# A change to a kernel

A Trainium2 kernel in Tile for eight cores. Each change is traced through the code before it is run; then its result is given, and at the end why.

## The inputs

From the reference program:

~~~python
D_MODEL = 1024
BATCH = 1
SEQ = 1024
DEPTH = 1
N_META = 16
CHUNK = 64
GDN_HEADS = 8
GDN_DK = 128
GDN_DV = 128
RET_HEADS = 8
RET_DK = 128
RET_DV = 128
CONV_K = 4
D_FF = 2816
ROPE_BASE = 10000.0
EPS = 1e-6
GDN_QK = GDN_HEADS * GDN_DK
GDN_V = GDN_HEADS * GDN_DV
GDN_CONV = 2 * GDN_QK + GDN_V
RET_QK = RET_HEADS * RET_DK
RET_V = RET_HEADS * RET_DV
PROJ_SIZES = (GDN_CONV, GDN_V, GDN_HEADS, GDN_HEADS, RET_QK, RET_QK, RET_V, RET_V, D_MODEL, D_MODEL)
D_PROJ = sum(PROJ_SIZES)
kernel_name = "hybrid_gdn_retention_macaron_layer"
_drawn_inputs = setup_float32
def setup_float32(seed: int = 0) -> dict:
    key = jax.random.key(0)
    ks = jax.random.split(key, 20)
    f32 = jnp.float32
    nrm = lambda k, shape, scale: jax.random.normal(k, shape, f32) * scale
    gain = lambda k, shape: 1.0 + 0.02 * jax.random.normal(k, shape, f32)
    dt = jnp.exp(jax.random.uniform(ks[8], (DEPTH, GDN_HEADS), f32, math.log(1e-3), math.log(1e-1)))
    return {
        "x": nrm(ks[0], (BATCH, SEQ, D_MODEL), 1.0),
        "meta_tokens": nrm(ks[1], (N_META, D_MODEL), 1.0),
        "ffn1_norm": gain(ks[2], (DEPTH, D_MODEL)),
        "ffn1_w_in": nrm(ks[3], (DEPTH, D_MODEL, 2 * D_FF), D_MODEL ** -0.5),
        "ffn1_w_out": nrm(ks[4], (DEPTH, D_FF, D_MODEL), D_FF ** -0.5),
        "mix_norm": gain(ks[5], (DEPTH, D_MODEL)),
        "w_in": nrm(ks[6], (DEPTH, D_MODEL, D_PROJ), D_MODEL ** -0.5),
        "gdn_conv_w": nrm(ks[7], (DEPTH, CONV_K, GDN_CONV), CONV_K ** -0.5),
        "gdn_a_log": jnp.log(jax.random.uniform(ks[9], (DEPTH, GDN_HEADS), f32, 1.0, 16.0)),
        "gdn_dt_bias": dt + jnp.log(-jnp.expm1(-dt)),
        "gdn_out_norm": gain(ks[10], (DEPTH, GDN_DV)),
        "ret_out_norm": gain(ks[11], (DEPTH, RET_V)),
        "w_branch_gdn": nrm(ks[12], (DEPTH, GDN_V, D_MODEL), GDN_V ** -0.5),
        "w_branch_ret": nrm(ks[13], (DEPTH, RET_V, D_MODEL), RET_V ** -0.5),
        "w_out": nrm(ks[14], (DEPTH, D_MODEL, D_MODEL), D_MODEL ** -0.5),
        "ffn2_norm": gain(ks[15], (DEPTH, D_MODEL)),
        "ffn2_w_in": nrm(ks[16], (DEPTH, D_MODEL, 2 * D_FF), D_MODEL ** -0.5),
        "ffn2_w_out": nrm(ks[17], (DEPTH, D_FF, D_MODEL), D_FF ** -0.5),
        "final_norm": gain(ks[18], (D_MODEL,)),
    }
def setup_float32(seed=0):
    import zlib
    import numpy as np
    out = dict(_drawn_inputs(seed))
    spreads = {}
    factors = {'ffn1_norm': 5.529,
     'mix_norm': 3.383,
     'gdn_out_norm': 27.853,
     'ret_out_norm': 30.308,
     'ffn2_norm': 21.386,
     'final_norm': 8.453}
    for name, (base, spread) in spreads.items():
        noise = np.random.default_rng([zlib.crc32(name.encode()), seed]).standard_normal(out[name].shape)
        drawn = base * np.exp(spread * noise) if base else spread * noise
        out[name] = __import__('jax').numpy.asarray(drawn.astype(out[name].dtype))
    for name, factor in factors.items():
        out[name] = (out[name] * factor).astype(out[name].dtype)
    return out
def setup_inputs():
    return {k: jnp.asarray(v).astype(jnp.bfloat16) for k, v in setup_float32(0).items()}
~~~

## The kernel

This version passes the check below. Parts that the changes do not touch are left out, as marked.

~~~python
from contextlib import ExitStack
import numpy as np
import ml_dtypes
import concourse.bass as bass
from concourse import mybir
from concourse.libnrt import ArmIdentity
from concourse.replica_groups import get_dma_mask_from_physical
BF = mybir.dt.bfloat16
F32 = mybir.dt.float32
AF = mybir.ActivationFunctionType
ALU = mybir.AluOpType
P = 128
EPS = 1e-6
# ... lines 14 to 16 left out
NPOS = 1152
PAD = 112
MEND = 93856
EARLY = 65536
# ... lines 21 to 32 left out
def bf(a):
    return np.asarray(a, dtype=np.float32).astype(ml_dtypes.bfloat16)
def const_blocks():
    i = np.arange(P)
    eye = np.eye(P, dtype=np.float32)
    rot = np.zeros((P, P), np.float32)
    rot[i[1::2], i[0::2]] = -1.0
# ... lines 40 to 46 stand in the diff
        hi = (i // b) % 2
        levels.append(((blk[:, None] == blk[None, :]) & (hi[:, None] == 1) & (hi[None, :] == 0)).astype(np.float32))
    up1 = levels[0].T.copy()
# ... lines 50 to 55 stand in the diff
    ang = np.repeat(inv, 2)[:, None] * j[None, :]
    cos, sin = np.cos(ang), np.sin(ang)
    out = np.zeros((8, P, 4, NPOS), np.float64)
    for h in range(8):
        lg = np.log1p(-(2.0 ** (-5.0 - h)))
        up = np.exp(lg * (j - 520.0))
        dn = np.exp(-lg * (j - 520.0)) * P**-0.5
        for n, t in enumerate((cos * up, sin * up, cos * dn, sin * dn)):
            out[h, :, n, PAD:] = t
    return bf(out.reshape(8 * P, 4 * NPOS))
def kernel(tc, ins, outs):
    with tc.manual_schedule():
        build(tc, ins, outs)
def build(tc, ins, outs):
    nc = tc.nc
    V, S, G, T = nc.vector, nc.scalar, nc.gpsimd, nc.tensor
    out = outs[0]
    def mm(o, lhsT, rhs, st, sp):
        T.matmul(o, lhsT=lhsT, rhs=rhs, start=st, stop=sp)
    def dma(o, i):
        nc.sync.dma_start(out=o, in_=i)
    def sdma(o, i):
        nc.scalar.dma_start(out=o, in_=i)
    def tt(o, a, b, op):
        V.tensor_tensor(out=o, in0=a, in1=b, op=op)
    eye_np, cb_np, cf_np = const_blocks()
    eye_d = nc.inline_tensor(eye_np)
# ... lines 83 to 88 stand in the diff
    tmp = es.enter_context(tc.sbuf_pool(name="tmp", bufs=2))
    ps = es.enter_context(tc.psum_pool(name="ps", bufs=7))
    psS = es.enter_context(tc.psum_pool(name="psS", bufs=1))
    def bank(shape, dt=F32):
        return ps.tile(shape, dt, name="bank", tag="bank")
    def reg(start):
        pos = [start]
        def al(name, shape, dt=BF, at=None):
            n = int(np.prod(shape[1:])) * (2 if dt == BF else 4)
            n = (n + 31) // 32 * 32
            o = pos[0] if at is None else at
            t = arena.tile(shape, dt, name=name, offset=o)
            if at is None:
                pos[0] += n
            al.at[name] = o
            return t
        al.pos = pos
        al.at = {}
        return al
# ... lines 108 to 110 left out
    eye = eyet[:]
    ones, rotm, mle, hgt, hge, eye2, nup1, nlo1 = (cb[:, n, :] for n in range(8))
    nlvl = [None] + [cb[:, 8 + n, :] for n in range(6)]
    eyef, trif = cf[:, 0, :], cf[:, 1, :]
# ... lines 115 to 119 left out
    tga = keep.tile([P, 16, P], BF, name="tga")
    ysA = keep.tile([P, 8, P], BF, name="ysA")
    ysB = keep.tile([P, 8, P], BF, name="ysB")
    yrA = keep.tile([P, 8, P], BF, name="yrA")
    yrB = keep.tile([P, 8, P], BF, name="yrB")
# ... lines 125 to 129 left out
    gnw, rnw = vec[:, 24:25], vec[:, 25:26]
    eps = keep.tile([P, 1], F32, name="eps")
    eps4 = keep.tile([P, 1], F32, name="eps4")
# ... lines 133 to 150 left out
    WHO = Gr.at["wh"]
# ... lines 152 to 194 left out
        for c0, off in cols:
# ... lines 196 to 200 left out
    V.scalar_tensor_tensor(out=sq1, in0=xin[:, 1, :], scalar=1.0, in1=xin[:, 1, :], op0=ALU.mult, op1=ALU.mult, accum_out=xss[:, 1:2])
# ... lines 202 to 205 left out
    V.tensor_scalar(out=xms[:], in0=xmt[:], scalar1=xss[0:4, 2:3], scalar2=None, op0=ALU.mult)
    for s in range(2):
        V.tensor_scalar(out=xsc[:, s, :], in0=xin[:, s, :], scalar1=xss[:, s : s + 1], scalar2=None, op0=ALU.mult)
# ... lines 209 to 211 left out
    for k in range(8):
        ks = slice(k * P, (k + 1) * P)
        pt = bank([P, 260], BF)
# ... lines 215 to 240 left out
    cm = tc.collective(replica_groups=GROUPS, shared_outs=[rv[:], nall[:], yrA[:], yrB[:]], sems=6)
    cc = es.enter_context(cm)
    s_pair, s_ag, s_ya, s_yb, s_o0, s_o1 = cc.sems
    for arm in tc.SwitchCoreId([mybir.EngineType.Pool], n=128):
        pa, mask = route(arm, (arm.logical % 8) ^ 1)
        cc.remote_dma(rv[:].rearrange("p k f -> p (k f)"), send[:].rearrange("p k f -> p (k f)"), remote_sem=s_pair, pid=pa.pnc, routing_id=pa.rid, dma_engine_mask=mask)
    cc.wait_inc(s_pair, 16, acquire=[rv[:]])
# ... lines 248 to 252 left out
    class Norm:
# ... lines 254 to 257 left out
        def feed(self, k):
            row = self.src[:, k, 0 : self.n]
            sq = tmp.tile([P, self.n], BF, name="sq", tag="sq", bufs=3)
# ... lines 261 to 263 left out
            self.wait.append((k, sq))
        def reduce(self):
            k, sq = self.wait.pop(0)
# ... lines 267 to 298 left out
    inc = cc.remote_dma_broadcast_einops(nall[:], n2T[:].rearrange("p k f -> p (k f)"), remote_sem=s_ag, repeat="R p f -> S p R f")
# ... lines 300 to 303 left out
    S.activation(sml[:, 2:3], sml[:, 0:1], AF.Exp)
    S.preload_act_table_set("silu_and_others")
    C9 = [P, 9, P]
    M = reg(0)
    kT, vT = (M(f"cT{n}", [P, NPOS]) for n in (1, 2))
    D2 = M("D2", C9)
    rqr = M("rqr", [P, 2, NPOS])
    rkt = M("rkt", C9)
    scT = M("scT", C9)
    Sr = M("Sr", [P, 8, P])
    rvt = M("rvt", C9)
    D1 = M("D1", C9)
# ... lines 316 to 318 left out
    qT = M("cT0", [P, NPOS])
    QK = M("QK", C9)
    assert M.pos[0] >= 32768
    zr = M("zr", [P, 9, 256])
    X = M("X", C9)
    Y = M("Y", C9)
# ... lines 325 to 328 left out
    yb = M("yb", [P, 8, P])
    ba = M("ba", [P, 2, 9], F32)
    sm = M("sm", [P, 24, 9], F32)
    assert M.pos[0] <= EARLY, M.pos
    E = reg(EARLY)
    raw = E("raw", [P, 3, 1044])
    diag = E("diag", [P, 12, P])
# ... lines 336 to 341 stand in the diff
    for t in (kT, vT, qT):
        G.memset(t[:, 0:PAD], 0.0)
# ... lines 344 to 349 stand in the diff
    def gate(w, pg, e, d):
        for k in range(8):
            mm(pg[:, e, :], w[:, k, d * P : d * P + P], n2T[:, k, 0:P], k == 0, k == 7)
    for q in range(2):
        pg = bank([P, 4, P])
        for e in range(4):
            gate(wgb, pg, e, 4 * q + e)
        S.activation(tga[:, 8 + 4 * q : 12 + 4 * q, :], pg[:], AF.Tanh, scale=0.5)
    cc.wait_inc(s_ag, inc, acquire=[nall[:]])
    Bx = reg(MEND)
    wbr = Bx("wbr", [P, 8, 1024])
    dma(wbr[:], ins["w_branch_ret"][0].rearrange("(k p) f -> p k f", p=P))
    V.tensor_copy(nmt[:, :, PAD:].rearrange("p k (r t) -> p k r t", t=2), nal[:, :, :, 128:130].rearrange("p r k t -> p k r t"))
    def proj(col, dst, base, part):
        if part < 2:
            pp = bank([P, 4, P])
            for k in range(8):
                mm(pp[:], wh[:, k, col : col + P], nal[:, 4 * part : 4 * part + 4, k, 0:P], k == 0, k == 7)
            j0 = base + 16 + 512 * part
            src, o = pp[:].rearrange("p a b -> p (a b)"), dst[:, j0 : j0 + 512]
        else:
            pp = bank([P, 16])
            for k in range(8):
                mm(pp[:], wh[:, k, col : col + P], nmt[:, k, PAD:], k == 0, k == 7)
            src, o = pp[:], dst[:, base : base + 16]
        def evac(eng):
            if eng is S:
                S.copy(o, src)
            else:
                V.tensor_copy(o, src)
        return evac
    def conv(n):
        for j0, w in ((0, 16), (16, 512), (528, 512)):
            pc = bank([P, w])
            for i in range(4):
# ... lines 385 to 390 stand in the diff
            lw = nmt[:, k, :] if c == 0 else nal[:, c - 1, k, 0:P]
            mm(pz[:], lw, wh[:, k, 640:1026], k == 0, k == 7)
        V.tensor_copy(ba[:, :, c], pz[:, 0:2])
        if c > 0:
            S.activation(zr[:, c, :], pz[:, 2:258], AF.Silu)
        jk = tmp.tile([P, P], BF, name="jk", tag="jk")
        S.activation(jk[:], pz[:, 258:386], AF.Copy, scale=1.0 / P, accum_out=rmn[:, c : c + 1])
# ... lines 398 to 404 stand in the diff
        return sqt
    def colsum(sqt, o):
        pq = bank([P, 9])
        for c in range(9):
            mm(pq[:, c : c + 1], sqt[:, c * P : c * P + P], ones[:, 0:1], True, True)
        V.tensor_copy(sc(o), pq[:])
    for part in (2, 0, 1):
        proj(128, raw[:, 1, :], 4, part)(V)
    zpass(1)
    zpass(2)
    conv(1)
    for c in (3, 4):
        zpass(c)
    ksq = colsq(kT, V)
    for c in (5, 6, 7, 8):
        zpass(c)
    S.preload_act_table_set("natural_log_exp_and_others")
    colsum(ksq, L)
    zpass(0)
    evv = [proj(256, raw[:, 2, :], 4, 2), proj(256, raw[:, 2, :], 4, 0)]
    V.tensor_scalar(out=sc(S0), in0=ba[:, 0, :], scalar1=-1.0, scalar2=None, op0=ALU.mult)
    V.tensor_scalar(out=sc(S1), in0=ba[:, 1, :], scalar1=sml[:, 1:2], scalar2=None, op0=ALU.add)
    s01, s23, v01 = sm[:, S0 : S1 + 1, :], sm[:, S2 : S3 + 1, :], sm[:, V0 : V1 + 1, :]
    V.scalar_tensor_tensor(out=s23, in0=s01, scalar=-1.0, in1=s01, op0=ALU.mult, op1=ALU.min)
    S.activation(sc(L), sc(L), AF.Ln, bias=eps[:])
    S.activation(s23, s23, AF.Exp)
    S.activation(s23, s23, AF.Ln, bias=1.0)
    V.scalar_tensor_tensor(out=v01, in0=s01, scalar=0.0, in1=s23, op0=ALU.max, op1=ALU.add)
    V.tensor_scalar(out=sc(GG), in0=sc(V1), scalar1=sml[:, 2:3], scalar2=-1.0, op0=ALU.mult, op1=ALU.mult)
    V.tensor_scalar(out=sc(L), in0=sc(L), scalar1=-0.5, scalar2=None, op0=ALU.mult)
    S.activation(sc(BETA), sc(V0), AF.Exp, scale=-1.0)
    evv[0](S)
    evv[1](S)
# ... lines 438 to 467 stand in the diff
            kc = kT[:, (c0 + e) * P : (c0 + e + 1) * P]
            mm(pgm[:, e, :], kc, kc, True, True)
        for e in range(3):
            c = c0 + e
            V.scalar_tensor_tensor(out=Am[:, c, :], in0=pgm[:, e, :], scalar=sm[:, BETA, c : c + 1], in1=D1[:, c, :], op0=ALU.mult, op1=ALU.mult)
    def umat(c0):
        pu = bank([P, 3, P], BF)
        for e in range(3):
            T.transpose(pu[:, e, :], Am[:, c0 + e, :], eye)
        cs = slice(c0, c0 + 3)
        S.copy(Um[:, cs, :], pu[:])
        tt(X[:, cs, :], pu[:], b3(nup1, 3), ALU.mult)
# ... lines 480 to 489 stand in the diff
    amat(0)
    ymat(0)
    amat(3)
    ymat(3)
    umat(0)
# ... lines 495 to 501 left out
    tt(X[:], X[:], b3(eye, 9), ALU.add)
    evq = [proj(512, rqk[:, 1, :], PAD, 2)]
    ev1(S)
    evq[0](V)
# ... lines 506 to 512 stand in the diff
    evq[1](S)
    tt(sc(KW), sc(KW), sc(BETA), ALU.mult)
    for c in range(8):
        G.tensor_scalar(out=EI[:, c, :], in0=eye, scalar1=sm[:, EGL, c : c + 1], scalar2=None, op0=ALU.mult)
    def bcn(n, c0, w):
        return sm[:, n, c0 : c0 + w].unsqueeze(2).to_broadcast([P, w, P])
    def ktok(c0, w):
        pk = bank([P, w, P], BF)
        for e in range(w):
            T.transpose(pk[:, e, :], kT[:, (c0 + e) * P : (c0 + e + 1) * P], eye)
        tt(vk[:, c0 : c0 + w, P:], pk[:], bcn(KW, c0, w), ALU.mult)
        tt(kd[:, c0 : c0 + w, :], pk[:], bcn(KD, c0, w), ALU.mult)
    def vtok(c0, w):
        pk = bank([P, w, P], BF)
        for e in range(w):
            T.transpose(pk[:, e, :], vT[:, (c0 + e) * P : (c0 + e + 1) * P], eye)
        tt(vk[:, c0 : c0 + w, 0:P], pk[:], bcn(BETA, c0, w), ALU.mult)
    def qkm(c0):
        pqk = bank([P, 4, P])
        for e in range(4):
            c = c0 + e
            mm(pqk[:, e, :], kT[:, c * P : c * P + P], qT[:, c * P : c * P + P], True, True)
        tt(QK[:, c0 : c0 + 4, :], pqk[:], D2[:, c0 : c0 + 4, :], ALU.mult)
    rparts = ((0, 512), (512, 1024), (1024, 1152))
    rab = {}
    def rmul(n, i):
        c0, c1 = rparts[i]
        w = c1 - c0
        bb = tmp.tile([P, 512], BF, name="rb", tag="rb", bufs=6)
        tt(bb[:, 0:w], rqk[:, n, c0:c1], tab[:, 2 * n + 1, c0:c1], ALU.mult)
        G.tensor_tensor(out=rqk[:, n, c0:c1], in0=rqk[:, n, c0:c1], in1=tab[:, 2 * n, c0:c1], op=ALU.mult)
        rab[n, i] = bb
    def rrot(n, i):
        c0, c1 = rparts[i]
# ... lines 547 to 555 stand in the diff
            c = c0 + e
            T.transpose(pt[:, e, :], rqr[:, 1, c * P : c * P + P], eye)
        S.copy(rkt[:, c0 : c0 + 3, :], pt[:])
    def rsc(c0):
        psc = bank([P, 4, P])
        for e in range(4):
            c = c0 + e
            mm(psc[:, e, :], rqr[:, 1, c * P : c * P + P], rqr[:, 0, c * P : c * P + P], True, True)
        tt(scT[:, c0 : c0 + 4, :], psc[:], b3(mle, 4), ALU.mult)
# ... lines 565 to 574 stand in the diff
    def rout(c0):
        po = rpo[c0] = bank([P, 4, P])
        for e in range(4):
            c = c0 + e
            mm(po[:, e, :], rqr[:, 0, c * P : c * P + P], Sr[:, c - 1, :], True, False)
            mm(po[:, e, :], scT[:, c, :], rvt[:, c, :], False, True)
    def rstat(c0):
        po = rpo[c0]
        for e in range(4):
            jk = tmp.tile([P, P], BF, name="jk", tag="jk")
            S.activation(jk[:], po[:, e, :], AF.Square, accum_out=rvar[:, c0 - 1 + e : c0 + e])
# ... lines 586 to 599 stand in the diff
    def pj(col, dst, base, part):
        return lambda: proj(col, dst, base, part)(S)
    raw0, rk_, rq_ = raw[:, 0, :], rqk[:, 1, :], rqk[:, 0, :]
    qs = []
    def qsq():
# ... lines 605 to 623 stand in the diff
        b = 1 << li
        Q = Qb[li % 3]
        def half(t, h, c0, n):
            return t[:, c0 : c0 + n, :].rearrange("p c (g h w) -> p c g h w", h=2, w=b)[:, :, :, h, :]
        def half1(t, h, c):
            return t[:, c, :].rearrange("p (g h w) -> p g h w", h=2, w=b)[:, :, h, :]
        msk = nlvl[li].rearrange("p (g h w) -> p g h w", h=2, w=b)[:, :, 0, :]
        grp = ((0, 5), (5, 4))
        for c0, n in grp:
            pQ = bank([P, n, 64])
            for e in range(n):
                mm(pQ[:, e, :], Um[:, c0 + e, :], half1(Y, 0, c0 + e), True, True)
            tt(half(Q, 0, c0, n), pQ[:].rearrange("p c (g w) -> p c g w", w=b), msk.unsqueeze(1).to_broadcast([P, n, 64 // b, b]), ALU.mult)
        fill.pop()()
# ... lines 638 to 667 stand in the diff
    MT = M("MT", C9, at=M.at["D1"])
    Sg = M("Sg", C9, at=M.at["Y"])
    vn = M("vn", [P, 8, P], at=M.at["Um"])
    ya = M("ya", [P, 8, P], at=M.at["X"])
    oA = M("oA", [P, 8, P], F32, at=M.at["Qb0"])
    sps = [None]
    def uwc(c0, n):
        pw = bank([P, n, 256])
        for e in range(n):
            mm(pw[:, e, :], X[:, c0 + e, :], vk[:, c0 + e, :], True, True)
        S.copy(uw[:, c0 : c0 + n, :], pw[:])
    def mtc(c0, n):
        pm = bank([P, n, P])
        for e in range(n):
            mm(pm[:, e, :], uw[:, c0 + e, P:], kd[:, c0 + e, :], True, True)
        tt(MT[:, c0 : c0 + n, :], EI[:, c0 : c0 + n, :], pm[:], ALU.subtract)
    def wtc(c0):
        pt = bank([P, 4, P])
        for e in range(4):
            mm(pt[:, e, :], vk[:, c0 + e, P:], X[:, c0 + e, :], True, True)
        S.copy(wT[:, c0 : c0 + 4, :], pt[:])
    def chain(t):
        if t % 4 == 0:
            sps[0] = psS.tile([P, 4, P], F32, name="sps", tag="sps0")
        dst = sps[0][:, t % 4, :]
        mm(dst, kd[:, t, :], uw[:, t, 0:P], True, t == 0)
# ... lines 694 to 721 stand in the diff
                V.scalar_tensor_tensor(out=sq[:], in0=row, scalar=1.0, in1=row, op0=ALU.mult, op1=ALU.mult, accum_out=acc)
            else:
                S.activation(sq[:], row, AF.Square, accum_out=acc)
# ... lines 725 to 741 stand in the diff
        for _ in range(n):
            i = gstep[0]
            if i == 32:
                return
            if i % 16 == 0:
                gpg.append(bank([P, 4, P]))
            d = i // 4
# ... lines 749 to 836 stand in the diff
        f = len(wo2)
        dma(tile3, wo2_d[:, f : f + n, :])
        wo2.extend(tile3[:, e, :] for e in range(n))
    h2 = hown
    n3T = n2T
    h2b = ysA
    mrg = ysB
    for q in range(4):
        pa_ = bank([P, 2, P])
        for e in range(2):
            d = 2 * q + e
            for r in range(8):
                mm(pa_[:, e, :], wbg[:, r, d * P : d * P + P], yrA[:, r, :], r == 0, r == 7)
        ds = slice(2 * q, 2 * q + 2)
        m1 = tmp.tile([P, 2, P], F32, name="m1", tag="rb", bufs=6)
        V.scalar_tensor_tensor(out=m1[:], in0=tga[:, ds, :], scalar=1.0, in1=pa_[:], op0=ALU.add, op1=ALU.mult)
        tt(mrg[:, ds, :], m1[:], m2[:, ds, :], ALU.add)
    for n in (9, 10):
        ldw2(n, arena.tile([P, 8, 2, 256], BF, name=f"w2_{n}", offset=EARLY + 8192 * (n - 9)))
    for nm, n, o in (("wo2a", 8, 49152), ("wo2b", 8, MEND), ("wo2c", 1, EARLY + 24576)):
        ldwo2(n, arena.tile([P, n, 1024], BF, name=nm, offset=o)[:])
    ldwo2(1, rv[:].rearrange("p k n -> p (k n)")[:, 0:1024].unsqueeze(1))
    fnb = send[:].rearrange("p k n -> p (k n)")[:, 0:1024]
    dma(fnb, ins["final_norm"].rearrange("(a b) -> a b", a=1).to_broadcast([P, 1024]))
    pss = psS.tile([P, P], F32, name="pss3", tag="sps0")
    sqs = []
    for q in range(4):
        po = bank([P, 2, P])
# ... lines 865 to 868 left out
        ds = slice(2 * q, 2 * q + 2)
        tt(h2[:, ds, 0:P], hown[:, ds, 0:P], po[:], ALU.add)
        for d in (2 * q, 2 * q + 1):
            V.tensor_scalar(out=n3T[:, d, 0:P], in0=h2[:, d, 0:P], scalar1=w2[:, d : d + 1], scalar2=None, op0=ALU.mult)
        sq = tmp.tile([P, 2, P], BF, name="sq3", tag="sq3", bufs=4)
        S.activation(sq[:], h2[:, ds, 0:P], AF.Square)
        sqs.append(sq)
    rs3 = tmp.tile([P, P], F32, name="rs3", bufs=1)
    def rowfac():
        for d in range(8):
            mm(pss[:], ones, sqs[d // 2][:, d % 2, :], d == 0, d == 7)
        S.activation(rs3[:], pss[:], AF.Ln, bias=eps4[:], scale=1.0 / 1024)
        S.activation(rs3[:], rs3[:], AF.Exp, scale=-0.5)
        S.preload_act_table_set("silu_and_others")
    ldwo2(4, arena.tile([P, 4, 1024], BF, name="wo2d", offset=WHO + 7680)[:])
    act2 = arena.tile([P, 22, P], BF, name="act2", offset=WHO)
    of = arena.tile([P, 1024], BF, name="of", offset=WHO + 5632)
    for n in range(11):
        pg = bank([P, 4, P])
        for s in range(2):
            for e in range(2):
                for k in range(8):
                    mm(pg[:, 2 * s + e, :], w2t[n][:, k, s, e * P : e * P + P], n3T[:, k, 0:P], k == 0, k == 7)
        if n == 0:
            rowfac()
        gu = tmp.tile([P, 4, P], BF, name="gu", tag="rb", bufs=6)
        tt(gu[:], pg[:], b3(rs3[:], 4), ALU.mult)
        sg = tmp.tile([P, 2, P], BF, name="sg2", tag="sg2")
        S.activation(sg[:], gu[:, 0:2, :], AF.Silu)
        tt(act2[:, 2 * n : 2 * n + 2, :], sg[:], gu[:, 2:4, :], ALU.mult)
    S.copy(h2b[:], h2[:, :, 0:P])
# ... lines 900 to 905 stand in the diff
            for e in range(4):
                mm(pf[hf][:, e * P : e * P + P], h2b[:, 4 * hf + e, :], eye, False, False)
    for f in range(16):
        ffo(0, f)
        ffo(1, f)
# ... lines 911 to 924 stand in the diff
            cc.remote_dma(evs[hf][:, me, :], of[:, 512 * hf : 512 * hf + 512], remote_sem=(s_o0, s_o1)[hf], pid=pa.pnc, routing_id=pa.rid, dma_engine_mask=mask)
    for arm in tc.SwitchCoreId([mybir.EngineType.Pool], n=128):
        if arm.logical % 8 == 0:
            arrivals = sum(bin(route(ARMS[arm.logical + r], 0)[1]).count("1") for r in range(8))
            for hf in range(2):
                cc.wait_inc((s_o0, s_o1)[hf], arrivals, acquire=[evs[hf]])
    ov = out[0].rearrange("(r p) f -> p r f", p=P)
    with tc.If(pid == 0):
        for hf in range(2):
            for r in range(0, 8, 4):
                dma(ov[:, r : r + 4, 512 * hf : 512 * hf + 512], evs[hf][:, r : r + 4, :])
    es.close()
~~~

## The check

Each version is built for the chip and then run in the instruction-level simulator with its race detector on. The run must end, and the outputs must be finite and agree with the reference within bounds. A version can fail by a data race, a semaphore race, a deadlock, NaN or inf, wrong values, a read of memory that it has not written, or a refusal by the build. The simulator fills memory that was never written with NaN and refuses most reads of bytes that still belong to an earlier tile. Tile gives a tile its slot at its first write; tiles of one tag take their slots in the order in which the code first writes them, while other ready work may be reordered; a deadlock over slots is found when the kernel is built.

## Change 1, to the kernel above

~~~diff
--- before.py
+++ after.py
@@ -40,7 +40,7 @@
     rot[i[0::2], i[1::2]] = 1.0
     m_le = (i[:, None] <= i[None, :]).astype(np.float32)
     hide_gt = np.where(i[:, None] > i[None, :], -30000.0, 0.0)
-    hide_ge = np.where(i[None, :] >= i[:, None], 30000.0, 0.0)
+    hide_ge = np.where(i[None, :] >= i[:, None], -30000.0, 0.0)
     levels = []
     for b in (1, 2, 4, 8, 16, 32, 64):
         blk = i // (2 * b)
@@ -50,6 +50,11 @@
     parts = [np.ones((P, P)), rot, m_le, hide_gt, hide_ge, 2.0 * eye, -up1, -levels[0]] + [-v for v in levels[1:]]
     f = [eye, m_le]
     return bf(eye), bf(np.concatenate(parts, 1)), np.concatenate(f, 1).astype(np.float32)
+def sel_blocks():
+    s = np.zeros((3, 32, 9, P), np.float32)
+    for c in range(9):
+        s[:, c:27:9, c, :] = 1.0
+    return bf(s.reshape(96, 9 * P))
 def rope_tables():
     inv = 1.0 / (10000.0 ** np.linspace(0.0, 1.0, 64))
     j = np.arange(1040, dtype=np.float64)
@@ -83,6 +88,7 @@
     cb_d = nc.inline_tensor(cb_np)
     cf_d = nc.inline_tensor(cf_np)
     rope_d = nc.inline_tensor(rope_tables())
+    sel_d = nc.inline_tensor(sel_blocks())
     es = ExitStack()
     keep = es.enter_context(tc.sbuf_pool(name="keep", bufs=1))
     arena = es.enter_context(tc.sbuf_pool(name="arena", bufs=1))
@@ -336,6 +342,7 @@
     nmt = E("nmt", [P, 8, P])
     rqk = E("rqk", [P, 2, NPOS])
     tab = E("tab", [P, 4, NPOS])
+    sel = E("sel", [96, 9, P])
     assert E.pos[0] <= MEND, E.pos
     G.memset(nmt[:], 0.0)
     G.memset(raw[:, :, 0:4], 0.0)
@@ -344,6 +351,7 @@
     G.memset(rqk[:, :, 0:PAD], 0.0)
     for n in (4, 5, 6, 7, 8, 9, 10, 11, 0, 1, 2, 3):
         G.tensor_scalar(out=diag[:, n, :], in0=eye, scalar1=vec[:, 26 + n : 27 + n], scalar2=None, op0=ALU.mult)
+    dma(sel[:], sel_d[:, :].rearrange("p (n q) -> p n q", n=9))
     dma(tab[:], rope_d[bass.ds(pid * 128, 128), :].rearrange("p (n q) -> p n q", n=4))
     ldwh((384, 4112), (0, 0))
     ldgate(wga, 8208)
@@ -385,6 +393,10 @@
                 mm(pc[:], diag[:, 4 * n + i, :], raw[:, n, 1 + j0 + i : 1 + j0 + i + w], i == 0, i == 3)
             S.activation((qT, kT, vT)[n][:, PAD + j0 : PAD + j0 + w], pc[:], AF.Silu)
     rmn = tmp.tile([P, 9], F32, name="rmn", bufs=1)
+    wd = tmp.tile([P, 3, 32], BF, name="wd", bufs=1)
+    rr = tmp.tile([P, 3, 9], F32, name="rr", bufs=1)
+    scl = tmp.tile([96, P], BF, name="scl", bufs=1)
+    G.memset(wd[:], 0.0)
     def zpass(c):
         pz = bank([P, 386])
         for k in range(8):
@@ -398,7 +410,7 @@
         V.tensor_scalar(out=rvt[:, c, :], in0=pz[:, 258:386], scalar1=rmn[:, c : c + 1], scalar2=None, op0=ALU.subtract)
     def sc(n):
         return sm[:, n, :]
-    (BETA, GG, L, GC, GL, NGL, HM, EG, SQ, KW, KD, EGL, T0, T1, MS, FA, S0, S1, S2, S3, V0, V1) = range(22)
+    (BETA, GG, L, GL, NGL, GC, HM, EG, SQ, KW, KD, EGL, T0, T1, MS, FA, S0, S1, S2, S3, V0, V1) = range(22)
     def colsq(t, eng):
         sqt = tmp.tile([P, NPOS], BF, name="sqt", tag="sqt", bufs=1)
         eng.tensor_tensor(out=sqt[:], in0=t[:], in1=t[:], op=ALU.mult)
@@ -438,30 +450,36 @@
     pG = bank([P, 9])
     mm(pG[:], trif, sc(GG), True, True)
     V.tensor_copy(sc(GC), pG[:])
-    tt(sc(HM), sc(GC), sc(L), ALU.subtract)
     tt(sc(GL), sc(GC), sc(L), ALU.add)
     tt(sc(NGL), sc(L), sc(GC), ALU.subtract)
+    q3 = sm[:, GL : GC + 1, :]
+    V.tensor_copy(wd[:, :, 0:9], q3)
+    tt(rr[:], q3, wd[:, :, 0:9], ALU.subtract)
+    V.tensor_copy(wd[:, :, 9:18], rr[:])
+    tt(rr[:], rr[:], wd[:, :, 9:18], ALU.subtract)
+    V.tensor_copy(wd[:, :, 18:27], rr[:])
+    ev1 = proj(256, raw[:, 2, :], 4, 1)
+    pT = bank([96, P], BF)
+    T.transpose(pT[:], wd[:].rearrange("p a b -> p (a b)"), eye)
+    V.tensor_copy(scl[:], pT[:])
     def b3(t, n):
         return t.unsqueeze(1).to_broadcast([P, n, P])
+    def outer(o, rows, cols, c, hide):
+        a, b = slice(32 * rows, 32 * rows + 27), slice(32 * cols, 32 * cols + 27)
+        mm(o, sel[b, c, :], scl[b, :], True, False)
+        mm(o, scl[a, :], sel[a, c, :], False, False)
+        mm(o, eye, hide, False, True)
     def d1mat(c0):
         r1 = bank([P, 3, P])
         for e in range(3):
-            c = c0 + e
-            mm(r1[:, e, :], sm[:, HM, c : c + 1].to_broadcast([P, P]), eyef, True, False)
-            mm(r1[:, e, :], eye, hge, False, True)
-        for e in range(3):
-            c = c0 + e
-            S.activation(D1[:, c, :], r1[:, e, :], AF.Exp, bias=sm[:, GL, c : c + 1], scale=-1.0)
+            outer(r1[:, e, :], 0, 1, c0 + e, hge)
+        S.activation(D1[:, c0 : c0 + 3, :], r1[:], AF.Exp)
     def d2mat(c0):
         r2 = bank([P, 3, P])
         for e in range(3):
-            c = c0 + e
-            mm(r2[:, e, :], sm[:, GC, c : c + 1].to_broadcast([P, P]), eyef, True, False)
-            mm(r2[:, e, :], eye, hgt, False, True)
-        for e in range(3):
-            c = c0 + e
-            S.activation(D2[:, c, :], r2[:, e, :], AF.Exp, bias=sm[:, NGL, c : c + 1])
-        V.tensor_copy(sm[:, EGL, c0 : c0 + 3], r2[:, :, 127])
+            outer(r2[:, e, :], 1, 2, c0 + e, hgt)
+        S.activation(D2[:, c0 : c0 + 3, :], r2[:], AF.Exp)
+        V.tensor_copy(sm[:, KD, c0 : c0 + 3], r2[:, :, 127])
     def amat(c0):
         pgm = bank([P, 3, P])
         for e in range(3):
@@ -480,10 +498,9 @@
     def ymat(c0):
         cs = slice(c0, c0 + 3)
         tt(Y[:, cs, :], Am[:, cs, :], b3(nlo1, 3), ALU.mult)
-        tt(Y[:, cs, :], Y[:, cs, :], b3(eye, 3), ALU.add)
+        G.tensor_tensor(out=Y[:, cs, :], in0=Y[:, cs, :], in1=b3(eye, 3), op=ALU.add)
     for q in range(3):
         G.memset(Qb[q][:], 0.0)
-    ev1 = proj(256, raw[:, 2, :], 4, 1)
     d1mat(0)
     d1mat(3)
     d1mat(6)
@@ -506,7 +523,7 @@
     evq.append(proj(512, rqk[:, 1, :], PAD, 0))
     S.activation(sc(EG), sc(GC), AF.Exp)
     S.activation(sc(KW), sc(GL), AF.Exp)
-    tt(sc(KD), sc(EGL), sc(NGL), ALU.add)
+    tt(sc(EGL), sc(KD), sc(NGL), ALU.subtract)
     S.activation(sc(KD), sc(KD), AF.Exp)
     S.activation(sc(EGL), sc(EGL), AF.Exp)
     S.preload_act_table_set("silu_and_others")
@@ -547,9 +564,8 @@
         w = c1 - c0
         bb = rab[n, i]
         pr = bank([P, w])
-        mm(pr[:], rotm, bb[:, 0:w], True, False)
-        mm(pr[:], eye, rqk[:, n, c0:c1], False, True)
-        S.copy(rqr[:, n, c0:c1], pr[:])
+        mm(pr[:], rotm, bb[:, 0:w], True, True)
+        tt(rqr[:, n, c0:c1], rqk[:, n, c0:c1], pr[:], ALU.add)
     def rkeys(c0):
         pt = bank([P, 3, P], BF)
         for e in range(3):
@@ -565,10 +581,16 @@
     def rsum(c0):
         pkv = bank([P, 4, P])
         for e in range(4):
-            c = c0 + e
-            for j in range(c):
-                mm(pkv[:, e, :], rkt[:, j, :], rvt[:, j, :], j == 0, j == c - 1)
-        S.copy(Sr[:, c0 - 1 : c0 + 3, :], pkv[:])
+            j0, j1 = (0, e + 1) if c0 == 1 else ((0, 5) if e == 0 else (5, 5 + e))
+            for j in range(j0, j1):
+                mm(pkv[:, e, :], rkt[:, j, :], rvt[:, j, :], j == j0, j == j1 - 1)
+        if c0 == 1:
+            S.copy(Sr[:, 0:4, :], pkv[:])
+        else:
+            S.copy(r5[:], pkv[:, 0, :])
+            S.copy(Sr[:, 4, :], r5[:])
+            tt(Sr[:, 5:8, :], pkv[:, 1:4, :], b3(r5[:], 3), ALU.add)
+    r5 = tmp.tile([P, P], F32, name="r5", bufs=1)
     rvar = tmp.tile([P, 8], F32, name="rvar", bufs=1)
     rbs = tmp.tile([P, 8], F32, name="rbs", bufs=1)
     rpo = {}
@@ -586,14 +608,16 @@
         cs = slice(c0 - 1, c0 + 3)
         S.activation(rbs[:, cs], rvar[:, cs], AF.Ln, bias=eps[:], scale=1.0 / P)
         S.activation(rbs[:, cs], rbs[:, cs], AF.Exp, scale=-0.5)
-    def rgate(c):
-        c0, e = (1, c - 1) if c < 5 else (5, c - 5)
-        if True:
-            V.scalar_tensor_tensor(out=yb[:, c - 1, :], in0=rpo[c0][:, e, :], scalar=rbs[:, c - 1 : c], in1=zr[:, c, P:], op0=ALU.mult, op1=ALU.mult)
+    def ryb(c0):
+        tt(yb[:, c0 - 1 : c0 + 3, :], rpo[c0][:], zr[:, c0 : c0 + 4, P:], ALU.mult)
+    rdg = {}
+    def rdiag(c0):
+        d = rdg[c0] = tmp.tile([P, 4, P], BF, name="dg", tag="rb", bufs=6)
+        G.tensor_tensor(out=d[:], in0=b3(eye, 4), in1=rbs[:, c0 - 1 : c0 + 3].unsqueeze(2).to_broadcast([P, 4, P]), op=ALU.mult)
     def rfin(c0):
-        pt = bank([P, 4, P], BF)
+        pt = bank([P, 4, P])
         for e in range(4):
-            T.transpose(pt[:, e, :], yb[:, c0 - 1 + e, :], eye)
+            mm(pt[:, e, :], yb[:, c0 - 1 + e, :], rdg[c0][:, e, :], True, True)
         S.activation(ysB[:, c0 - 1 : c0 + 3, :], pt[:], AF.Copy, scale=rnw)
     def run(*fs):
         return lambda: [f() for f in fs]
@@ -605,19 +629,36 @@
         colsum(qs[0], SQ)
         S.activation(sc(SQ), sc(SQ), AF.Ln, bias=eps[:])
         S.activation(sc(SQ), sc(SQ), AF.Exp, scale=-0.5)
+    win2 = ins["ffn2_w_in"][0].rearrange("(k p) f -> p k f", p=P)
+    w2t = [None] * 11
+    def ldw2(n, t):
+        w2t[n] = t
+        for s in range(2):
+            dma(t[:, :, s, :], win2[:, :, 2816 * s + 256 * n : 2816 * s + 256 * n + 256])
+    Wx = reg(WHO)
+    post = {}
+    def ldout():
+        post["wou"] = Wx("wou", [P, 8, 1024])
+        dma(post["wou"][:], ins["w_out"][0].rearrange("(k p) f -> p k f", p=P))
+    def ldbg():
+        post["wbg"] = arena.tile([P, 8, 1024], BF, name="wbg", offset=EARLY)
+        dma(post["wbg"][:], ins["w_branch_gdn"][0].rearrange("(k p) f -> p k f", p=P))
+        ldw2(0, arena.tile([P, 8, 2, 256], BF, name="w2_0", offset=EARLY + 16384))
+    def c(f, *a):
+        return lambda: f(*a)
     fill = [
         pj(512, rk_, PAD, 1),
-        lambda: conv(2),
-        run(pj(384, rq_, PAD, 2), pj(384, rq_, PAD, 0), lambda: rmul(1, 0)),
-        run(pj(384, rq_, PAD, 1), lambda: rmul(1, 1), lambda: rmul(1, 2)),
-        run(pj(0, raw0, 4, 2), pj(0, raw0, 4, 0), lambda: ktok(0, 5)),
-        run(pj(0, raw0, 4, 1), lambda: rmul(0, 0), lambda: ktok(5, 4)),
-        run(lambda: rrot(1, 0), lambda: rrot(1, 1), lambda: rrot(1, 2), lambda: rmul(0, 1), lambda: rmul(0, 2)),
-        run(lambda: conv(0), lambda: S.preload_act_table_set("natural_log_exp_and_others"), lambda: qs.append(colsq(qT, G))),
-        run(lambda: rkeys(0), lambda: rkeys(3), lambda: rkeys(6), lambda: rrot(0, 0), lambda: rrot(0, 1), lambda: rrot(0, 2), lambda: vtok(0, 5)),
-        run(lambda: rsum(1), lambda: rsum(5), lambda: vtok(5, 4)),
-        run(lambda: rsc(1), lambda: rsc(5), lambda: qkm(1)),
-        lambda: None,
+        run(pj(384, rq_, PAD, 2), pj(384, rq_, PAD, 0), c(rmul, 1, 0)),
+        run(pj(384, rq_, PAD, 1), c(rmul, 1, 1), c(rmul, 1, 2)),
+        run(c(conv, 2), c(rmul, 0, 0), c(rmul, 0, 1), c(rmul, 0, 2)),
+        run(c(rrot, 1, 0), c(rrot, 1, 1), c(rrot, 1, 2), c(ktok, 0, 5)),
+        run(pj(0, raw0, 4, 2), pj(0, raw0, 4, 0)),
+        run(pj(0, raw0, 4, 1), c(rrot, 0, 0), c(rrot, 0, 1), c(rrot, 0, 2), ldout),
+        run(c(conv, 0), c(S.preload_act_table_set, "natural_log_exp_and_others"), lambda: qs.append(colsq(qT, G)), ldbg),
+        run(c(rkeys, 0), c(rkeys, 3), c(rkeys, 6), c(rsum, 1), c(ktok, 5, 4), c(vtok, 0, 5)),
+        run(c(rsum, 5), c(rsc, 1), c(vtok, 5, 4), qsq),
+        run(c(rsc, 5), c(rout, 1), c(rstat, 1), c(ryb, 1), c(rdiag, 1), c(qkm, 1)),
+        run(c(rout, 5), c(rstat, 5), c(ryb, 5), c(rdiag, 5), c(qkm, 5)),
     ]
     fill.reverse()
     for li in range(1, 7):
@@ -638,30 +679,20 @@
         for c0, n in grp:
             pX = bank([P, n, 64])
             for e in range(n):
-                mm(pX[:, e, :], eye, half1(X, 1, c0 + e), True, False)
-                mm(pX[:, e, :], Q[:, c0 + e, :], half1(X, 1, c0 + e), False, True)
+                mm(pX[:, e, :], Q[:, c0 + e, :], half1(X, 1, c0 + e), True, True)
             if li < 6:
                 pY = bank([P, n, 64])
                 for e in range(n):
                     mm(pY[:, e, :], X[:, c0 + e, :], half1(Q, 0, c0 + e), True, True)
-            S.copy(half(X, 1, c0, n), pX[:].rearrange("p c (g w) -> p c g w", w=b))
+            tt(half(X, 1, c0, n), half(X, 1, c0, n), pX[:].rearrange("p c (g w) -> p c g w", w=b), ALU.add)
             if li < 6:
                 tt(half(Y, 0, c0, n), half(Y, 0, c0, n), pY[:].rearrange("p c (g w) -> p c g w", w=b), ALU.add)
         if li <= 3:
             G.memset(Q[:], 0.0)
         fill.pop()()
-    w2t = [None] * 11
-    win2 = ins["ffn2_w_in"][0].rearrange("(k p) f -> p k f", p=P)
-    def ldw2(n, t):
-        w2t[n] = t
-        for s in range(2):
-            dma(t[:, :, s, :], win2[:, :, 2816 * s + 256 * n : 2816 * s + 256 * n + 256])
-    Wx = reg(WHO)
-    wou = Wx("wou", [P, 8, 1024])
-    dma(wou[:], ins["w_out"][0].rearrange("(k p) f -> p k f", p=P))
-    wbg = arena.tile([P, 8, 1024], BF, name="wbg", offset=EARLY)
-    dma(wbg[:], ins["w_branch_gdn"][0].rearrange("(k p) f -> p k f", p=P))
-    ldw2(0, arena.tile([P, 8, 2, 256], BF, name="w2_0", offset=EARLY + 16384))
+    wou, wbg = post["wou"], post["wbg"]
+    for n in (1, 2):
+        ldw2(n, arena.tile([P, 8, 2, 256], BF, name=f"w2_{n}", offset=8192 * (n - 1)))
     nw = nall[:].rearrange("p r f -> p (r f)")
     uw = M("uw", [P, 9, 256], at=M.at["Am"])
     wT = M("wT", C9, at=M.at["Qb0"] + 4096)
@@ -694,28 +725,29 @@
         if t > 0:
             mm(dst, MT[:, t, :], Sg[:, t, :], False, True)
         V.tensor_copy(Sg[:, t + 1, :], dst)
-    def gvn(c0):
-        pw = bank([P, 4, P])
-        for e in range(4):
+    def gvn(c0, n):
+        pw = bank([P, n, P])
+        for e in range(n):
             mm(pw[:, e, :], wT[:, c0 + e, :], Sg[:, c0 + e, :], True, True)
-        tt(vn[:, c0 - 1 : c0 + 3, :], uw[:, c0 : c0 + 4, 0:P], pw[:], ALU.subtract)
-    def gqs(c0):
-        pi = bank([P, 4, P])
-        for e in range(4):
+        tt(vn[:, c0 - 1 : c0 - 1 + n, :], uw[:, c0 : c0 + n, 0:P], pw[:], ALU.subtract)
+    def gqs(c0, n):
+        pi = bank([P, n, P])
+        for e in range(n):
             c = c0 + e
             mm(pi[:, e, :], qT[:, c * P : c * P + P], Sg[:, c, :], True, True)
-        for e in range(4):
+        for e in range(n):
             S.activation(oA[:, c0 - 1 + e, :], pi[:, e, :], AF.Copy, scale=sm[:, EG, c0 + e : c0 + e + 1])
-    def gqk(c0):
-        po = bank([P, 4, P])
-        for e in range(4):
+    def gqk(c0, n):
+        po = bank([P, n, P])
+        for e in range(n):
             c = c0 + e
             mm(po[:, e, :], QK[:, c, :], vn[:, c - 1, :], True, True)
-        oA4 = oA[:, c0 - 1 : c0 + 3, :]
-        tt(oA4, oA4, po[:], ALU.add)
-    def gsq(c0):
-        cs = slice(c0, c0 + 4)
-        for e in (1, 0, 3, 2):
+        o = oA[:, c0 - 1 : c0 - 1 + n, :]
+        tt(o, o, po[:], ALU.add)
+    gdg = {}
+    def gsq(c0, n):
+        cs = slice(c0, c0 + n)
+        for e in range(n):
             sq = tmp.tile([P, P], BF, name="sqo", tag="sqo", bufs=4)
             row, acc = oA[:, c0 - 1 + e, :], sm[:, MS, c0 + e : c0 + e + 1]
             if e % 2:
@@ -725,17 +757,20 @@
         tt(sm[:, T0, cs], sm[:, T0, cs], sm[:, MS, cs], ALU.mult)
         S.activation(sm[:, T1, cs], sm[:, T0, cs], AF.Ln, bias=eps[:], scale=1.0 / (P * P))
         S.activation(sm[:, T1, cs], sm[:, T1, cs], AF.Exp, scale=-0.5)
-    def gya(c0):
-        cs = slice(c0, c0 + 4)
+    def goz(c0, n, eng):
+        cs = slice(c0, c0 + n)
+        rows = slice(c0 - 1, c0 - 1 + n)
+        eng.tensor_tensor(out=ya[:, rows, :], in0=oA[:, rows, :], in1=zr[:, cs, 0:P], op=ALU.mult)
+    def gdiag(c0, n, eng):
+        cs = slice(c0, c0 + n)
         V.scalar_tensor_tensor(out=sm[:, FA, cs], in0=sm[:, T1, cs], scalar=P**-0.5, in1=sm[:, SQ, cs], op0=ALU.mult, op1=ALU.mult)
-        for e in range(4):
-            c = c0 + e
-            V.scalar_tensor_tensor(out=ya[:, c - 1, :], in0=oA[:, c - 1, :], scalar=sm[:, FA, c : c + 1], in1=zr[:, c, 0:P], op0=ALU.mult, op1=ALU.mult)
-    def gtr(c0):
-        pt = bank([P, 4, P], BF)
-        for e in range(4):
-            T.transpose(pt[:, e, :], ya[:, c0 - 1 + e, :], eye)
-        S.activation(ysA[:, c0 - 1 : c0 + 3, :], pt[:], AF.Copy, scale=gnw)
+        d = gdg[c0] = tmp.tile([P, n, P], BF, name="dg", tag="rb", bufs=6)
+        eng.tensor_tensor(out=d[:], in0=b3(eye, n), in1=bcn(FA, c0, n), op=ALU.mult)
+    def gtr(c0, n):
+        pt = bank([P, n, P])
+        for e in range(n):
+            mm(pt[:, e, :], ya[:, c0 - 1 + e, :], gdg[c0][:, e, :], True, True)
+        S.activation(ysA[:, c0 - 1 : c0 - 1 + n, :], pt[:], AF.Copy, scale=gnw)
     gpg = []
     gstep = [0]
     def ga(n):
@@ -749,88 +784,85 @@
             for k in range(2 * (i % 4), 2 * (i % 4) + 2):
                 mm(gpg[-1][:, d % 4, :], wga[:, k, d * P : d * P + P], n2T[:, k, 0:P], k == 0, k == 7)
             gstep[0] = i + 1
-    for c in (0, 2, 4, 6):
-        uwc(c, 2)
-    rout(1)
-    qkm(5)
+    m2 = tmp.tile([P, 8, P], F32, name="m2", bufs=1)
+    pbr = []
+    def bret(d):
+        if d % 4 == 0:
+            pbr.append(bank([P, 4, P]))
+        for r in range(8):
+            mm(pbr[-1][:, d % 4, :], wbr[:, r, d * P : d * P + P], yrB[:, r, :], r == 0, r == 7)
+    def bretm(q):
+        V.scalar_tensor_tensor(out=m2[:, 4 * q : 4 * q + 4, :], in0=tga[:, 8 + 4 * q : 12 + 4 * q, :], scalar=1.0, in1=pbr[q][:], op0=ALU.add, op1=ALU.mult)
+    tt(sm[:, T0, :], sm[:, SQ, :], sm[:, SQ, :], ALU.mult)
+    uwc(0, 2)
+    uwc(2, 2)
+    rfin(1)
     mtc(1, 3)
+    uwc(4, 2)
+    chain(0)
+    rfin(5)
+    inc = cc.remote_dma_broadcast_einops(yrB[:], ysB[:], remote_sem=s_yb, rearrange="R p S f -> S p R f")
+    uwc(6, 2)
+    chain(1)
+    mtc(4, 4)
+    ga(2)
+    chain(2)
+    wtc(1)
     ga(1)
-    chain(0)
-    rstat(1)
-    ga(2)
-    chain(1)
-    rout(5)
-    mtc(4, 4)
-    for n in (1, 2):
-        ldw2(n, arena.tile([P, 8, 2, 256], BF, name=f"w2_{n}", offset=8192 * (n - 1)))
-    wtc(1)
+    chain(3)
     uwc(8, 1)
-    chain(2)
-    rgate(1)
-    ga(2)
-    rstat(5)
-    chain(3)
-    rgate(2)
     ga(2)
     chain(4)
-    gvn(1)
-    gqs(1)
+    gvn(1, 4)
+    gqs(1, 4)
     chain(5)
-    rgate(3)
-    gqk(1)
     wtc(5)
     ga(2)
     chain(6)
-    rgate(4)
-    rfin(1)
+    gqk(1, 4)
+    gvn(5, 2)
+    gqs(5, 2)
+    chain(7)
     ga(2)
-    chain(7)
-    qsq()
-    gvn(5)
-    gqs(5)
-    rgate(5)
-    rgate(6)
-    ga(2)
+    gqk(5, 2)
+    gvn(7, 2)
+    gqs(7, 2)
+    gsq(1, 4)
+    goz(1, 4, G)
+    goz(5, 2, G)
+    cc.wait_inc(s_yb, inc, acquire=[yrB[:]])
+    bret(0)
+    gqk(7, 2)
+    gsq(7, 2)
+    goz(7, 2, V)
+    gsq(5, 2)
+    gdiag(7, 2, V)
+    gdiag(1, 4, G)
+    gdiag(5, 2, V)
+    bret(1)
+    bret(2)
+    bret(3)
+    gtr(7, 2)
+    gtr(5, 2)
+    gtr(1, 4)
+    incA = cc.remote_dma_broadcast_einops(yrA[:], ysA[:], remote_sem=s_ya, rearrange="R p S f -> S p R f")
     for n in (3, 4):
-        ldw2(n, arena.tile([P, 8, 2, 256], BF, name=f"w2_{n}", offset=16384 + 8192 * (n - 3)))
-    gqk(5)
-    rgate(7)
-    rgate(8)
-    ga(2)
-    rfin(5)
-    inc = cc.remote_dma_broadcast_einops(yrB[:], ysB[:], remote_sem=s_yb, rearrange="R p S f -> S p R f")
-    tt(sm[:, T0, :], sm[:, SQ, :], sm[:, SQ, :], ALU.mult)
-    gsq(1)
-    gsq(5)
-    ga(6)
-    gya(1)
-    ga(4)
-    gtr(1)
-    gya(5)
+        w = arena.tile([P, 8, 2, 256], BF, name=f"w2_{n}", offset=16384 + 8192 * (n - 3))
+        if n == 3:
+            G.memset(w[0:1, 0, 0, 0:8], 0.0)
+        ldw2(n, w)
+    bretm(0)
     ga(32)
-    gtr(5)
-    incA = cc.remote_dma_broadcast_einops(yrA[:], ysA[:], remote_sem=s_ya, rearrange="R p S f -> S p R f")
-    cc.wait_inc(s_yb, inc, acquire=[yrB[:]])
-    m2 = tmp.tile([P, 8, P], F32, name="m2", bufs=1)
-    def bret(q):
-        pb_ = bank([P, 4, P])
-        for e in range(4):
-            d = 4 * q + e
-            for r in range(8):
-                mm(pb_[:, e, :], wbr[:, r, d * P : d * P + P], yrB[:, r, :], r == 0, r == 7)
-        V.scalar_tensor_tensor(out=m2[:, 4 * q : 4 * q + 4, :], in0=tga[:, 8 + 4 * q : 12 + 4 * q, :], scalar=1.0, in1=pb_[:], op0=ALU.add, op1=ALU.mult)
-    bret(0)
+    for d in range(4, 8):
+        bret(d)
+    bretm(1)
     S.preload_act_table_set("silu_and_others")
     for q in range(2):
         S.activation(tga[:, 4 * q : 4 * q + 4, :], gpg[q][:], AF.Tanh, scale=0.5)
     S.preload_act_table_set("natural_log_exp_and_others")
-    bret(1)
     cc.wait_inc(s_ya, incA, acquire=[yrA[:]])
     for n, o in ((5, MEND + 16384), (6, MEND + 24576), (7, 32768), (8, 40960)):
-        w = arena.tile([P, 8, 2, 256], BF, name=f"w2_{n}", offset=o)
-        if n == 5:
-            G.memset(w[0:1, 0, 0, 0:8], 0.0)
-        ldw2(n, w)
+        ldw2(n, arena.tile([P, 8, 2, 256], BF, name=f"w2_{n}", offset=o))
     wo2_d = ins["ffn2_w_out"][0].rearrange("(k p) f -> p k f", p=P)
     wo2 = []
     def ldwo2(n, tile3):
@@ -900,6 +932,7 @@
     S.preload_act_table_set("natural_log_exp_and_others")
     pf = [psS.tile([P, 512], F32, name="pf0", tag="sps0"), bank([P, 512])]
     ss = tmp.tile([P, 4], F32, name="ss", bufs=1)
+    pfw = m2[:].rearrange("p k f -> p (k f)")
     def ffo(hf, f):
         mm(pf[hf][:], act2[:, f, :], wo2[f][:, 512 * hf : 512 * hf + 512], f == 0, f == 21)
         if f == 0:
@@ -911,14 +944,24 @@
     for hf in range(2):
         for f in range(16, 22):
             ffo(hf, f)
+        pw, fw = pfw[:, 512 * hf : 512 * hf + 512], fnb[:, 512 * hf : 512 * hf + 512]
         sq = tmp.tile([P, 512], BF, name="sqf", tag="rb", bufs=6)
-        S.activation(sq[:], pf[hf][:], AF.Square, accum_out=ss[:, hf : hf + 1])
-    tt(ss[:, 2:3], ss[:, 0:1], ss[:, 1:2], ALU.add)
-    S.activation(ss[:, 3:4], ss[:, 2:3], AF.Ln, bias=eps4[:], scale=1.0 / 1024)
+        if hf == 0:
+            S.activation(sq[:], pf[0][:], AF.Square, accum_out=ss[:, 0:1])
+            tt(pw, pf[0][:], fw, ALU.mult)
+            V.tensor_scalar(out=ss[:, 0:1], in0=ss[:, 0:1], scalar1=1.0 / 1024, scalar2=4 * EPS, op0=ALU.mult, op1=ALU.add)
+        else:
+            S.activation(sq[:], pf[1][:], AF.Square, accum_out=ss[:, 1:2])
+            tt(pw, pf[1][:], fw, ALU.mult)
+    S.activation(ss[:, 3:4], ss[:, 1:2], AF.Ln, bias=ss[:, 0:1], scale=1.0 / 1024)
     S.activation(ss[:, 3:4], ss[:, 3:4], AF.Exp, scale=-0.5)
     evs = [nw[:, 4096 * hf : 4096 * hf + 4096].rearrange("p (r f) -> p r f", r=8) for hf in range(2)]
     for hf in range(2):
-        V.scalar_tensor_tensor(out=of[:, 512 * hf : 512 * hf + 512], in0=pf[hf][:], scalar=ss[:, 3:4], in1=fnb[:, 512 * hf : 512 * hf + 512], op0=ALU.mult, op1=ALU.mult)
+        hs_ = slice(512 * hf, 512 * hf + 512)
+        if hf == 0:
+            S.activation(of[:, hs_], pfw[:, hs_], AF.Copy, scale=ss[:, 3:4])
+        else:
+            V.tensor_scalar(out=of[:, hs_], in0=pfw[:, hs_], scalar1=ss[:, 3:4], scalar2=None, op0=ALU.mult)
         for arm in tc.SwitchCoreId([mybir.EngineType.Pool], n=128):
             me = arm.logical % 8
             pa, mask = route(arm, 0)
~~~

### Trace

1. The hunks in order:
- `hge` flips sign.
- `sel_blocks` and `sel` [96,9,128] are added, with one DMA.
- `wd`, `rr` and `scl` are added, and GL, NGL, GC become rows 3, 4, 5 of `sm`.
- `d1mat`/`d2mat` use `outer`, three matmuls per slice of one bank. KD, not EGL, takes column 127.
- One `ymat` add moves to GpSimd, and `ev1` moves up.
- `rrot`, `rsum` and the X update replace identity or prefix matmuls by adds.
- `rgate` becomes `ryb`/`rdiag`, `gya` becomes `goz`/`gdiag`, and `rfin`/`gtr` become matmuls with diagonals.
- The fill list is reordered, and the `wou`, `wbg`, `w2_0` loads move into it.
- The tail, `bret` and the w2 loads are reordered.
- The final norm goes through `pfw`, a view of `m2`.

2. Does the arena hold `sel`? raw takes 6272 bytes, diag 3072, nmt 2048, rqk 4608, tab 9216, sel 2304. From 65536 the end is 93056, below 93856. The assert holds.

3. Are the split values right? `wd` is zeroed whole, then columns 0:9, 9:18, 18:27 take the high, middle and low parts. The transpose puts quantity a, part t, chunk c at partition 32a+9t+c. `s[:, c:27:9, c, :] = 1.0` selects rows c, c+9, c+18. For c=0 these are 0, 9, 18; for c=8 they are 8, 17, 26. Rows 27 to 31 are unused. Everything read was written.

4. Do the exponents match? Old D1 was exp(GL_i − (GC_j − L_j) − 30000 on j≥i). New D1 is exp(GL_i + NGL_j − 30000 there), the same. D2 is NGL_i + GC_j with `hgt`, also the same. Column 127 is unmasked and equals NGL_i + GC_127, the old KD sum. `tt(sc(EGL), sc(KD), sc(NGL), ALU.subtract)` recovers GC_127 before KD is exponentiated. Values agree.

5. How do the `outer` matmuls sit in the array? For `outer(r1[:, e, :], 0, 1, ...)`, a = 0:27 and b = 32:59. `mm(o, sel[b, c, :], scl[b, :], True, False)` contracts partitions 32 to 58, so its row tile starts at 32. `mm(o, scl[a, :], sel[a, c, :], False, False)` contracts 0 to 26, so its row tile starts at 0. Both operands of each matmul share a start partition, so the shapes are legal. For d2, rows=1 and cols=2 give row tiles 64, then 32. All write 128 partitions by 128 columns of the same slice of one bank.

6. Does anything separate those two writes? Both are TensorE instructions, so the dependency is queue order only, with no semaphore between them. The Trainium skill's page on PSUM states that different row tiles cannot access one bank at the same time, that software must synchronise them, and that such writes at four or more fp32 columns raised the collision error. Its TensorE page shows row tiles 0 and 32 running together about 4 ns apart. In-order completion does not help, because the second starts while the first streams. Here 128 columns overlap in every quadrant, and the second accumulates onto the first. The sequence occurs nine times in d1 and nine in d2. The old code had only 128-row contractions there. Nothing printed puts a wait between them. This suspicion stays open as a bank conflict.

7. Does the fill list keep its order? Twelve entries meet twelve pops over li = 1..6. rqk[1] parts 2 and 0 precede the loop and part 1 is entry 0; `rmul(1,0)` is entry 1. rqk[0] is complete at entry 2 and `rmul(0,·)` is entry 3. Tag `rb` then holds (1,0) to (0,2), six tiles in six slots, and `rrot(1,·)` in entry 4 frees three. It closes.

8. Do the early loads overwrite live bytes? `ldout` in entry 6 follows the last `proj`, which reads `wh`. `ldbg` in entry 7 covers 65536 to 90112: raw, diag, nmt, rqk and most of tab. `conv(0)` precedes it in that entry and `rrot(0,·)` ran in entry 6. w2_1 and w2_2 at 0 to 16384 cover kT, vT, D2, rqr, rkt, scT and the start of Sr; their last readers, `qkm(5)` and `rout(5)`, are in entry 11. Closed by the code's order.

9. `rsum`: for c0=1, e=0 sums j=0 and e=3 sums j=0..3. For c0=5, e=0 sums 0..4 into `r5`; e=1 sums j=5, and e=3 sums 5..7, with `r5` added. These are the old prefixes. `rrot` and the X update add the term that the identity matmul supplied.

10. Diagonals: out[d,t] = Σ yb[k,d]·diag[k,t] is a scaled transpose. `rdiag` follows `rstat`, and `gdiag` follows each `gsq`. GpSimd operands are all SBUF. T0 is set before the first `gsq`.

11. Chain: `mtc(1,3)` follows `uwc(0,2)` and `uwc(2,2)`; `mtc(4,4)` follows `uwc(6,2)` and precedes `chain(4)`. `gvn(7,2)` reads uw[8] after `uwc(8,1)`, and Sg[8] after `chain(7)`. `goz` writes ya over X after `wtc(5)`, X's last reader.

12. Banks: nine `ga` steps hold gpg[0]; pbr[0] is held from `bret(0)` to `bretm(0)`. Five of seven remain for short tiles. gpg[1] opens in `ga(32)`, after pbr[0] is read. No slot cycle appears. The s_yb wait now precedes the yrA broadcast, but every core sends yrB before that wait, so no core waits on an unsent message.

13. Final norm: ss[0] becomes ss0/1024 + 4·EPS and serves as the bias for ss1/1024. `pfw` reuses m2 after its last read in the mrg loop. Correct.

14. Values, lifetimes and slots hold where printed. The fault found is in `outer`: back-to-back writes from row tiles 32 and 0, and 64 and 32, to the same bank with only queue order between them. It lies in straight-line code on every run, ahead of the solve. The forecast is a PSUM bank conflict reported as a race; the remaining doubt is whether the check models row tiles as concurrent.

Verdict before the run: it fails with a data race (chance of passing: 42 in 100).

### Result

The version failed with a data race.

~~~text
concourse.bass_interp.WorkerRaceCondition: Worker process crashed during simulation: 1 (exit code 1), 2 (exit code 1), 3 (exit code 1), 4 (exit code 1), 6 (exit code 1), 7 (exit code 1), 8 (exit code 1)
Worker 1 raised bass_rust.PsumBankConflict: PSUM bank conflict (core 0): PE WRITE(bank_1289) and the earlier PE WRITE(bank_1289) both use PSUM bank 5, partitions 0-31, and nothing orders them: the earlier instruction is PE instruction #1253 and engine PE is only synchronized with PE instructions through #1251. PSUM collision: two Tensor Engine matmuls from different row tiles (stationary operands at SBUF partitions 32 and 0, tiling mode 32x128) write the same PSUM bank quadrant (partitions 0-127 and 0-127) without ordering. The PE array runs different row tiles of one tiling mode concurrently; [cut]
Prior Instruction I-1290 :  PE Matmult wait:S[DVE_88]>=91 out=[dt.float32@bank_1289_set:[[384, 128], [1, 128]]] in=[dt.bfloat16@scl_1045_set+4096:[[128, 27], [1, 128]], dt.bfloat16@sel_945_set+36864:[[1152, 27], [1, 128]]] start_tensor_calc=True stop_tensor_calc=False tile_size=(32, 128) tile_position=(32, 0) ldweights=False  layer=timed_kernel
Current Instruction I-1291 :  PE Matmult out=[dt.float32@bank_1289_set:[[384, 128], [1, 128]]] in=[dt.bfloat16@sel_945_set:[[1152, 27], [1, 128]], dt.bfloat16@scl_1045_set:[[128, 27], [1, 128]]] start_tensor_calc=False stop_tensor_calc=False tile_size=(32, 128) tile_position=(0, 0) ldweights=False  layer=timed_kernel
Prior Instruction Traceback:
File "kernel.py", line 73, in kernel
build(tc, ins, outs)
File "kernel.py", line 504, in build
d1mat(0)
File "kernel.py", line 475, in d1mat
outer(r1[:, e, :], 0, 1, c0 + e, hge)
File "kernel.py", line 469, in outer
~~~

## Trying a fix

Step 6 found it: prior I-1290 (PE #1253, row tile 32) and I-1291 (row tile 0) write bank_1289. `d2mat` repeats it with tiles 64 and 32. Contracting all 96 partitions against zero-padded scalars keeps both products and removes the row tiles. The message is partly cut.

~~~diff
--- before.py
+++ after.py
@@ -344,4 +344,5 @@
     tab = E("tab", [P, 4, NPOS])
     sel = E("sel", [96, 9, P])
+    scl = E("scl", [96, 3, P])
     assert E.pos[0] <= MEND, E.pos
     G.memset(nmt[:], 0.0)
@@ -396,6 +397,6 @@
     wd = tmp.tile([P, 3, 32], BF, name="wd", bufs=1)
     rr = tmp.tile([P, 3, 9], F32, name="rr", bufs=1)
-    scl = tmp.tile([96, P], BF, name="scl", bufs=1)
     G.memset(wd[:], 0.0)
+    G.memset(scl[:], 0.0)
     def zpass(c):
         pz = bank([P, 386])
@@ -462,11 +463,11 @@
     pT = bank([96, P], BF)
     T.transpose(pT[:], wd[:].rearrange("p a b -> p (a b)"), eye)
-    V.tensor_copy(scl[:], pT[:])
+    for q in range(3):
+        V.tensor_copy(scl[32 * q : 32 * q + 32, q, :], pT[32 * q : 32 * q + 32, :])
     def b3(t, n):
         return t.unsqueeze(1).to_broadcast([P, n, P])
     def outer(o, rows, cols, c, hide):
-        a, b = slice(32 * rows, 32 * rows + 27), slice(32 * cols, 32 * cols + 27)
-        mm(o, sel[b, c, :], scl[b, :], True, False)
-        mm(o, scl[a, :], sel[a, c, :], False, False)
+        mm(o, sel[:, c, :], scl[:, cols, :], True, False)
+        mm(o, scl[:, rows, :], sel[:, c, :], False, False)
         mm(o, eye, hide, False, True)
     def d1mat(c0):
~~~

Both products now start at partition 0 and contract 96 rows, more than a 64-row tile holds, so no smaller row tiles remain. Zeros in the other two quantities' rows cancel the extra selector ones. The new `scl` takes 768 bytes and ends at 93824, below 93856. The main remaining risks are an earlier tile in those bytes at left-out lines and a fault later in the reordered tail that the crash hid. Chance of passing: 77 in 100.

The patched version passed the check.

The run confirms that the pair of short row tiles was the fault, and that `scl` fits at its new place in the arena; the patched version was not run on a chip. It cures the fault and keeps `outer`, the split values and the rest of the change. It gives up the short 27-row contractions and their possible overlap. The printed lines show no other place to mend.

## Why change 1 failed

The Trainium skill's page on PSUM states the deciding rule: different row tiles may not write one bank at the same time, and software has to order them. Before the change, each slice in `d1mat` and `d2mat` took two contractions of 128 partitions, so no short row tiles met there.

A chip would be harmed: the same page gives error 1004 as measured for such writes at four or more fp32 columns; this kernel was not run on one.

The trace in hindsight. The forecast was right. Steps 5 and 6 found the pair and the rule, and step 14 made it the forecast. The count "nine in d2" in step 6 assumes three `d2mat` calls, which lie in left-out lines. Step 14's doubt, "whether the check models row tiles as concurrent", is settled: it does. The failing version was built, and a deadlock over slots is found at the build, so the slot claims of steps 7 and 12 were tested there. Its run stopped at `d1mat(0)`, so it tested none of the values or lifetimes in steps 7 to 13. The patched version keeps those parts, and its pass supports them in the simulator only.

To carry over. When matmuls that contract short partition slices write the same PSUM bank and quadrant, whether or not they accumulate, work out each slice's start partition: matmuls from different row tiles of one tiling mode need more than queue order between them. Padding with zeros to a common partition range keeps them in one row position.
